# A change to a kernel

A Trainium2 kernel in raw Bass. Each change is traced through the code before it is run; then its result is given, and at the end why.

## The inputs

From the reference program:

~~~python
D_MODEL = 1024
BATCH = 1
SEQ = 256
DEPTH = 4
DEC_BATCH = 8
DEC_SEQ = 16
PAST_LEN = 128
CHUNK = 64
N_META = 16
N_MIXERS = 3
N_A = (DEPTH + N_MIXERS - 1) // N_MIXERS
N_B = (DEPTH + N_MIXERS - 2) // N_MIXERS
N_C = DEPTH // N_MIXERS
N_HEADS = 16
N_KV_HEADS = 4
HEAD_DIM = D_MODEL // N_HEADS
GROUP = N_HEADS // N_KV_HEADS
IDX_HEADS = 8
IDX_DIM = 64
TOP_K_MAX = 256
Q_BLOCK = 128
NEG_INF = -1e30
N_BUCKETS = 32
MAX_DISTANCE = 128
D_RNN = D_MODEL
LRU_BLOCKS = 4
LRU_BLOCK = D_RNN // LRU_BLOCKS
CONV_B = 4
LRU_C = 8.0
CONV_C = 3
D_FF = -(-8 * D_MODEL // (3 * 256)) * 256
RMS_EPS = 1e-6
kernel_name = "hybrid_dsa_rglru_shortconv_stream_step"
~~~

The reference program's inputs, by name, type and shape:

~~~text
x_prompt: float32 [1, 256, 1024]
x_sample: float32 [8, 16, 1024]
cache_k: float32 [2, 8, 128, 4, 64]
cache_v: float32 [2, 8, 128, 4, 64]
cache_kidx: float32 [2, 8, 128, 64]
state_h: float32 [1, 8, 1024]
state_conv_b: float32 [1, 8, 3, 1024]
state_conv_c: float32 [1, 8, 2, 1024]
meta_tokens: float32 [16, 1024]
rel_bias: float32 [32, 16]
norm_mix: float32 [4, 1024]
norm_ffn: float32 [4, 1024]
norm_final: float32 [1024]
a_wq: float32 [2, 1024, 1024]
a_wk: float32 [2, 1024, 256]
a_wv: float32 [2, 1024, 256]
a_wo: float32 [2, 1024, 1024]
a_wiq: float32 [2, 1024, 512]
a_wik: float32 [2, 1024, 64]
a_wiw: float32 [2, 1024, 8]
b_wy: float32 [1, 1024, 1024]
b_by: float32 [1, 1024]
b_wx: float32 [1, 1024, 1024]
b_bx: float32 [1, 1024]
b_conv_w: float32 [1, 4, 1024]
b_conv_b: float32 [1, 1024]
b_wr: float32 [1, 4, 256, 256]
b_br: float32 [1, 1024]
b_wi: float32 [1, 4, 256, 256]
b_bi: float32 [1, 1024]
b_lam: float32 [1, 1024]
b_wo: float32 [1, 1024, 1024]
b_bo: float32 [1, 1024]
c_win: float32 [1, 1024, 3072]
c_conv_w: float32 [1, 3, 1024]
c_wo: float32 [1, 1024, 1024]
f_wg: float32 [4, 1024, 2816]
f_wu: float32 [4, 1024, 2816]
f_wd: float32 [4, 2816, 1024]
~~~

## The kernel

This version passes the check below. Parts that the changes do not touch are left out, as marked.

~~~python
from contextlib import ExitStack
import numpy as np
import concourse.bass as bass
from concourse import mybir
F32 = mybir.dt.float32
F32R = mybir.dt.float32r
BF16 = mybir.dt.bfloat16
ALU = mybir.AluOpType
ACT = mybir.ActivationFunctionType
D = 1024
CH = D // 128
META, SEQ = 16, 256
NP_TOK = META + SEQ
NB, NQ, PAST = 8, 16, 128
T = NP_TOK + NB * NQ
S0 = NP_TOK
DEPTH, FF = 4, 2816
FCH = FF // 128
HEADS, KVH, HD = 16, 4, 64
IH = 8
CHUNK = 64
EPS = 1e-6
KEYS_S = PAST + NQ
KEYS_A = META + 2 * CHUNK
KEYS_B = NP_TOK
TOPK_P, TOPK_S = 64, 36
ROUNDS_P = TOPK_P // 8
PAD_S = -TOPK_S % 8
ROUNDS_S = (TOPK_S + PAD_S) // 8
REL = NP_TOK - 1
RELW = REL + 128
TAKEN, INADM, DUMMY = -2.0 ** 127, -2.0 ** 126, 2.0 ** 126
MASKED = -1e30
RING = 4
AHEAD = 2
U_ATTN, U_REC, U_CONV, U_FFN = 25, 28, 32, 44 + 24
MIX = [U_ATTN, U_REC, U_CONV, U_ATTN]
UNIT0 = [sum(MIX[:l]) + l * U_FFN for l in range(DEPTH)]
NU = UNIT0[3] + MIX[3] + U_FFN
T_ATTN, T_REC, T_CONV, T_FFN = 25, 8 + 8 + 8, 24 + 8, 44 + 8
MIXT = [T_ATTN, T_REC, T_CONV, T_ATTN]
TILE0 = [sum(MIXT[:l]) + l * T_FFN for l in range(DEPTH)]
REC = [("x", 0), ("x", 1), ("y", 0), ("x", 2), ("x", 3), ("g", 0), ("y", 1), ("x", 4), ("x", 5), ("g", 1), ("y", 2),
       ("x", 6), ("x", 7), ("g", 2), ("y", 3), ("g", 3), ("y", 4), ("y", 5), ("y", 6), ("y", 7)]
def rec_unit(kind, m):
    k = REC.index((kind, m))
    return k, sum(1 for kd, _ in REC[:k] if kd != "g")
(P_NMIX, P_NFFN, P_NFIN, P_BY, P_BX, P_CW, P_CB, P_BR, P_BI, P_LAM, P_BO, P_CC) = (
    0, 4, 8, 9, 10, 11, 15, 16, 17, 18, 19, 20)
NPAR = 23
C_ID, C_DUP, C_D16, C_BSEL = 0, 128, 256, 272
NCONST = 280
BUCKET_FROM = [0, 1, 2, 3, 4, 5, 6, 7, 8, 12, 16, 23, 32, 46, 64, 91]
def bucket_runs():
    ends = BUCKET_FROM[1:] + [REL + 1]
    runs = []
    for b, (lo, hi) in enumerate(zip(BUCKET_FROM, ends)):
        runs.append((REL - hi + 1, hi - lo, b))
        if b and lo < 128:
            runs.append((REL + lo, min(hi, 128) - lo, 16 + b))
    return runs
XC_P, XC_S = 3 + NP_TOK, 3 + NQ
XCW = XC_P + NB * XC_S
CC_P, CC_S = 2 + NP_TOK, 2 + NQ
CCW = CC_P + NB * CC_S
def core_items():
    quads = []
    for gp in range(2):
        for t in range(2):
            for gi in range(2):
                quads.append([("prompt", gp, (t, gi, r)) for r in range(4)])
    for gp in range(2):
        for half in range(2):
            quads.append([("sample", gp, 4 * half + b) for b in range(4)])
    quads.append([("meta", gp, 0) for gp in range(2)])
    return quads
def program(nc, w_all, x_t, params, consts, rel_t, st_b, st_h, st_c, ck_t, cki_t, cv,
            y_t, k_t, v_t, ki_t, h_o, cb_o, cc_o):
    ctx = ExitStack()
    with ctx:
        cursor = [nc.sbuf_base if not callable(nc.sbuf_base) else nc.sbuf_base()]
        cursor[0] = (cursor[0] + 63) // 64 * 64
        def at(name, shape, dt, offset):
            return nc.alloc_sbuf_tensor_at(name, shape, dt, offset=offset)
        def size(shape, dt):
            n = int(np.prod(shape[1:])) * (2 if dt == BF16 else 4)
            return (n + 31) // 32 * 32
        def sb(name, shape, dt=F32):
            t = at(name, shape, dt, cursor[0])
            cursor[0] += size(shape, dt)
            return t
        class Region:
            def __init__(self, start, nbytes):
                self.at, self.end = start, start + nbytes
            def sb(self, name, shape, dt=F32):
                t = at(name, shape, dt, self.at)
                self.at += size(shape, dt)
                assert self.at <= self.end, (name, self.at - self.end)
                return t
        def sem(name):
            return ctx.enter_context(nc.semaphore(name))
# ... lines 102 to 130 left out
        R = Region(rh, hbytes)
# ... lines 132 to 147 left out
        R = Region(rb, buf_bytes)
# ... lines 149 to 158 left out
        R = Region(ra, buf_bytes)
        pt = [[R.sb(f"pt{s}{i}", [128, 512]) for i in range(3)] for s in range(2)]
        v_n = R.sb("v_n", [16, NB, 256])
        R = Region(rtemp, 4 * T * 4)
        NL = 5
# ... lines 164 to 167 left out
        R = Region(rh, hbytes)
# ... lines 169 to 177 left out
        R = Region(rh, hbytes)
# ... lines 179 to 183 left out
        bank = [ctx.enter_context(nc.psum_tensor(f"bank{n}", [128, 512], F32)) for n in range(8)]
        scratch = nc.dram_tensor("rel_scratch", (HEADS, 128, RELW), F32, kind="Internal").ap()
# ... lines 186 to 228 left out
        gate_out = sem("gate_out")
        th_ready, decays = sem("th_ready"), sem("decays")
        q_ready, sqrt_ready = sem("q_ready"), sem("sqrt_ready")
        h0_ready, xs_ready = sem("h0_ready"), sem("xs_ready")
# ... lines 233 to 238 left out
        NIT = [sum(len(quads[q]) for q in u) for u in use]
        QB = [0, len(use[0])]
        IB = [0, NIT[0]]
        def key_tiles(kind, t=0):
            if kind == "prompt":
                return [(0, META, "act"), (META, 128, "dve")] + ([(META + 128, 128, "act")] if t else [])
            if kind == "sample":
                return [(0, 128, "dve"), (128, NQ, "act")]
            return [(0, META, "act")]
        def kt_of(q):
            kind, _, what = quads[q][0]
            return key_tiles(kind, what[0] if kind == "prompt" else 0)
        def pt_counts(a, upto):
            n = {"act": 0, "dve": 0}
            for aa in range(a + 1):
                for j, q in enumerate(use[aa]):
                    if aa < a or j < upto:
                        for kt in kt_of(q):
                            n[kt[2]] += 1
            return n["act"], n["dve"]
        def o_group(a, j):
            kind = quads[use[a][j]][0][0]
            if kind == "prompt" and j % 2 == 0:
                return None
            return (j // 2 if kind == "prompt" else 4 + j - 8)
        NO = [9, 8]
        OB = [0, 9]
        def aff(i, k, c):
            return c if i is None else i * k + c
        C0 = [0, 0, 0, META]
        LAYER_OF_A = [0, 3]
        FED_MIX = []
        n = 0
        FED = []
# ... lines 273 to 286 left out
        OUTS = [5, 5 + 2, 5 + 2 + 1, 5 + 2 + 1 + 5]
        def out_views(a, j, dst):
            kind, gp, what = quads[use[a][j]][0]
            og = o_group(a, j)
            ps = bank[5 + og % 2]
            if kind == "prompt":
                c = META + 128 * what[0]
                return ps[:, 0:512].rearrange("p (r q) -> p r q", r=4), dst[:, 4 * gp:4 * gp + 4, c:c + 128]
            if kind == "sample":
                c = S0 + NQ * what
                return (ps[:, 0:256].rearrange("p (b r q) -> p r b q", b=4, r=4),
                        dst[:, 4 * gp:4 * gp + 4, c:c + 64].rearrange("p r (b q) -> p r b q", b=4))
            return ps[:, 0:128].rearrange("p (r q) -> p r q", r=8), dst[:, :, 0:META]
        block = ctx.enter_context(nc.Block())
        @block.sync
        def _(sp):
            def load(i, u, k):
                s = u % RING
                if u >= RING:
                    sp.wait_ge(lo_ready, aff(i, k, u - RING + 1))
                src = w_all[u] if i is None else w_all[bass.ds(i * k + u, 1)].rearrange("o p n -> (o p) n")
                sp.dma_start(raw[:, s, :], src).then_inc(raw_in[s], 16)
            for u in range(RING):
# ... lines 310 to 321 left out
        def _(pool):
# ... lines 323 to 325 left out
            def load_core(a):
                pool.dma_start(bias_p[:], bass.AP(scratch.tensor, offset=REL - (META + 128),
                                                  ap=[[RELW - 1, 128], [128 * RELW, HEADS], [1, NP_TOK]])).then_inc(in_bias, 16)
                for pr in range(2):
                    pool.dma_start(bias_s[:, pr, :], bass.AP(scratch.tensor, offset=8 * pr * 128 * RELW + REL - PAST,
                                   ap=[[128 * RELW, 8], [RELW - 1, NQ], [1, KEYS_S]])).then_inc(in_bias, 16)
                    pool.dma_start(bias_m[:, pr, :], bass.AP(scratch.tensor, offset=8 * pr * 128 * RELW + REL,
                                   ap=[[128 * RELW, 8], [RELW - 1, NQ], [1, META]])).then_inc(in_bias, 16)
                pool.dma_start(v_c[:], cv[a]).then_inc(in_bias, 16)
            def load_keys(a):
                pool.dma_start(ki_s[0:64, :, 0:PAST], cki_t[a]).then_inc(in_cache, 16)
                pool.dma_start(ki_s[64:128, :, 0:PAST], cki_t[a]).then_inc(in_cache, 16)
                for pr in range(2):
                    pool.dma_start(k_s[:, :, pr, 0:PAST], ck_t[a][:, pr]).then_inc(in_cache, 16)
            def squares(n, m, tile):
                if tile is not None:
                    pool.wait_ge(evacuated, tile + 1)
                if m == 0:
                    if n:
                        pool.wait_ge(ss_done, n)
                    pool.tensor_tensor(sqsum[:], x[:, m, :], x[:, m, :], ALU.mult).then_inc(acc_ready, 1)
                else:
                    pool.wait_ge(acc_ready, CH * n + m)
                    pool.tensor_tensor(sq[:], x[:, m, :], x[:, m, :], ALU.mult).then_inc(sq_ready, 1)
                    pool.wait_ge(sq_ready, (CH - 1) * n + m)
                    pool.tensor_tensor(sqsum[:], sqsum[:], sq[:], ALU.add).then_inc(acc_ready, 1)
            def histories(rows, first, step_, width, n):
                v = rows[:, :, first - width:first]
                return bass.AP(v.tensor, offset=v.offset, ap=[list(v.ap[0]), list(v.ap[1]), [step_, n], [1, width]])
            def recurrent(l):
                pool.wait_ge(unit_used, UNIT0[l])
                pool.memset(xe[:, :, 0:3], 0.0).then_inc(rows_set, 1)
                pool.wait_ge(in_small, 64)
                pool.tensor_copy(xe[:, :, XC_P:XCW].rearrange("p c (b w) -> p c b w", b=NB)[:, :, :, 0:3], stb[:]).then_inc(rows_set, 1)
                pool.wait_ge(rows_set, 2)
                def tap(m):
                    pool.wait_ge(xb_ready, 2 * m + 2)
                    if m >= 2:
                        pool.wait_ge(conv_ready, m - 1)
                    n = XCW - 3
                    pool.tensor_scalar(cv1[:, m % 2, 0:n], xe[:, m, 0:n], par[:, P_CW, m:m + 1], par[:, P_CB, m:m + 1],
                                       ALU.mult, ALU.add).then_inc(tap_ready, 1)
                def low(m):
                    pool.wait_ge(conv_hi, m + 1)
                    pool.tensor_tensor(b_lo[:, m, :], xc[:, m, :], b_hi[:, m, :].bitcast(F32), ALU.subtract).then_inc(xc_fed, 1)
                def restart(m):
                    pool.wait_ge(decays, 2 * m + 2)
                    first = a_r[:, m, S0:T].rearrange("p (b q) -> p b q", b=NB)[:, :, 0]
                    pool.tensor_tensor(h0a[:, m, :], first, sth[:, m, :], ALU.mult).then_inc(h0_ready, 1)
                    pool.wait_ge(h0_ready, 2 * m + 1)
                    pool.memset(first, 0.0).then_inc(h0_ready, 1)
                def scale(m):
                    pool.wait_ge(sqrt_ready, m + 1)
                    pool.tensor_tensor(xc[:, m, :], xc[:, m, :], qq[:, m, :], ALU.mult).then_inc(xs_ready, 1)
                def merge(m):
                    pool.wait_ge(tail, 3 * m + 3)
                    pool.wait_ge(gelu_ready, m + 1)
                    pool.tensor_tensor(y_b[:, m, :], y_b[:, m, :], qq[:, m, :], ALU.mult).then_inc(yh_ready, 1)
                for m in range(0, 6, 2):
                    tap(m)
                    tap(m + 1)
                    low(m)
                    low(m + 1)
                for m in range(4):
                    restart(m)
                tap(6)
                tap(7)
                low(6)
                scale(0)
                scale(1)
                low(7)
                pool.tensor_copy(hist_b[:], histories(xe, XC_P, XC_S, 3, 1 + NB)).then_inc(hist, 1)
                scale(2)
                scale(3)
                for m in range(4):
                    merge(m)
                for m in range(4, 8):
                    restart(m)
                scale(4)
                scale(5)
                merge(4)
                scale(6)
                merge(5)
                scale(7)
                merge(6)
                merge(7)
                pool.wait_ge(hist, 1)
                pool.dma_start(cb_o, hist_b[:]).then_inc(out_sem, 16)
                pool.dma_start(h_o, h_last).then_inc(out_sem, 16)
            for m in range(CH):
                if m % 2 == 0:
                    pool.wait_ge(in_x[m // 2], 16)
                squares(0, m, None)
            pool.wait_ge(in_rel, 16)
            runs = bucket_runs()
            for c, n, b in runs:
                pool.tensor_copy(rel_row[:, c:c + n], rel_sb[:, b:b + 1].to_broadcast([16, n])).then_inc(pool_set, 1)
            pool.wait_ge(pool_set, 3 + len(runs))
            pool.dma_start(scratch, rel_row[:].rearrange("h (o w) -> h o w", o=1).to_broadcast([HEADS, 128, RELW])).then_inc(rel_out, 16)
            load_keys(0)
            pool.wait_ge(rel_out, 16)
            load_core(0)
            for l in range(DEPTH):
                if l in LAYER_OF_A:
                    a = LAYER_OF_A.index(l)
                    if a:
                        pool.wait_ge(unit_used, UNIT0[l])
                        pool.memset(w_blk[:], 0.0).then_inc(pool_set, 1)
                        load_keys(a)
                        load_core(a)
                    pool.wait_ge(aux_ready, 3 * a + 1)
                    pool.dma_start(ki_t[a], kiw[0:64, :]).then_inc(out_sem, 16)
                    pool.wait_ge(evacuated, TILE0[l] + 9)
                    pool.dma_start(k_t[a][:, :, 0:NP_TOK], k_p[:]).then_inc(out_sem, 16)
                    for pr in range(2):
                        pool.dma_start(k_t[a][:, pr, NP_TOK:T].rearrange("p (b q) -> p b q", b=NB),
                                       k_s[:, :, pr, PAST:KEYS_S]).then_inc(out_sem, 16)
                    pool.dma_start(v_t[a], v_f[:]).then_inc(out_sem, 16)
                    pool.wait_ge(vt_ready, 2 * (a + 1))
                    for b in range(NB):
                        pool.dma_start(v_n[:, b, :], v_tok[NQ * b:NQ * b + NQ, 2, :]).then_inc(in_vnew, 16)
                if l == 1:
                    recurrent(l)
                if l == 2:
                    pool.wait_ge(conv_ready, 3 * CH)
                    pool.tensor_copy(hist_c[:], histories(ce, CC_P, CC_S, 2, 1 + NB)).then_inc(hist, 1)
# ... lines 452 to 460 left out
        def _(pe):
            def unit(i, u, k, blocks, rhs, c0, ps, first, last, fed_from=None, cols=128, off=0, done=True):
# ... lines 463 to 466 left out
                for n, (b, kc) in enumerate(blocks):
                    if fed_from is not None:
                        pe.wait_ge(fed, fed_from + kc + 1)
                    wh, wl = (w[:, s, b * 128:b * 128 + cols] for w in (w_hi, w_lo))
# ... lines 471 to 475 left out
            def bank_free(i, k, tile):
                if tile >= 4:
                    pe.wait_ge(evacuated, aff(i, k, tile - 3))
            full = [(b, b) for b in range(8)]
            def sum_squares(n):
                pe.wait_ge(acc_ready, CH * (n + 1))
                if n == 0:
                    pe.wait_ge(pool_set, 1)
                pe.matmul(bank[4][:, 0:T], ones[:], sqsum[:], start=True, stop=True).then_inc(ss_done, 1)
            def project(l, u0, t0, n4, rhs, c0, fed_from, norm=None):
                if norm is not None:
                    for j in range(4):
                        bank_free(None, 0, t0 + j)
# ... lines 489 to 497 left out
            def ffn(l):
                u0, t0 = UNIT0[l] + MIX[l], TILE0[l] + MIXT[l]
                project(l, u0, t0, 44 // 4, (a_hi, a_lo), C0[l], FED[l]["ffn"], 2 * l + 1)
                u0, t0 = u0 + 44, t0 + 44
                with pe.Fori(0, 2) as i:
                    for j in range(4):
                        bank_free(i, 4, t0 + j)
                        for w in range(3):
                            blocks = [(b, 8 * w + b) for b in range(8) if 8 * w + b < FCH]
                            unit(i, u0 + 3 * j + w, 12, blocks, (h_hi, h_lo), C0[l], bank[(t0 + j) % 4],
                                 w == 0, w == 2, FED[l]["hid"] if j == 0 else None)
            def attention(l, a):
# ... lines 510 to 513 left out
                def proj(j, cols=128):
                    bank_free(None, 0, t0 + j)
                    unit(None, u0 + j, 0, full, inp, 0, bank[(t0 + j) % 4], True, True,
                         f if j == 0 else None, cols)
# ... lines 518 to 542 left out
                def score_bank(r):
                    r += 24 * a
                    if r >= 2:
                        pe.wait_ge(relu_done, r - 1)
                    return bank[6 + r % 2]
                def stream_sum(b):
                    pe.wait_ge(relu_done, 24 * a + 6 * (b // 2) + 4 + b % 2 + 1)
                    pe.matmul(bank[4][:, 0:KEYS_S], w_blk[:, b, :], relu_s[b % 2][:], start=(b == 0),
                              stop=(b == NB - 1)).then_inc(wsum_done, 1)
# ... lines 552 to 590 left out
                def stream_q(gp, b, base):
                    return q_s[base:base + 64, gp, b].rearrange("p r q -> p (r q)")
                def logits(n):
                    kind, gp, what = items[n]
                    N = IB[a] + n
                    if n >= 3:
                        pe.wait_ge(lg_ready, N - 2)
                    ps = lbank[n % 3]
                    if kind == "prompt":
                        t, gi, r = what
                        keys, base, c = (KEYS_A, KEYS_B)[t], 64 * gi, META + 128 * t
                        pe.matmul(ps[:, 0:keys], ident_b[:], mask[t][:, 0:keys], start=True, stop=False)
                        mm = pe.matmul(ps[:, 0:keys], q_t[base:base + 64, 4 * gp + r, c - META:c - META + 128],
                                       k_p[base:base + 64, gp, 0:keys], start=False, stop=True)
                    elif kind == "sample":
                        b = what
                        pe.matmul(ps[:, 0:KEYS_S], sel_b[:, b, :], mask[2][:, 0:KEYS_S], start=True, stop=True)
                        for gi in range(2):
# ... lines 609 to 675 left out
            def recurrent(l):
                u0, t0, f = UNIT0[l], TILE0[l], FED[l]
                for k, (kind, m) in enumerate(REC):
                    if kind == "g":
                        pe.wait_ge(xc_fed, 2 * m + 2)
# ... lines 681 to 694 left out
            def conv(l):
                u0, t0, f = UNIT0[l], TILE0[l], FED[l]
                project(l, u0, t0, 6, (a_hi, a_lo), 0, f["in"], 2 * l)
                project(l, u0 + 24, t0 + 24, 2, (b_hi, b_lo), 0, f["v"])
# ... lines 699 to 708 left out
        def _(act):
# ... lines 710 to 717 left out
            def split(i, k, u):
                if i is None and u >= NU:
                    return
                s = u % RING
                if u >= RING:
                    act.wait_ge(unit_used, aff(i, k, u - RING + 1))
                act.wait_ge(raw_in[s], aff(i, 4 * k, 16 * (u // RING + 1)))
                nc.scalar.activation(w_hi[:, s, :], raw[:, s, :], ACT.Copy).then_inc(hi_ready, 1)
            def normed(n, m, tile, dst, g):
                if tile is not None:
                    act.wait_ge(evacuated, tile + 1)
                nc.scalar.activation(dst[:, m, :], x[:, m, :], ACT.Copy, scale=par[:, g, m:m + 1]).then_inc(xhi, 1)
            tables = [-1]
            def table(func):
                tables[0] += 1
                nc.scalar.activation(warm[:, tables[0]:tables[0] + 1], ones[:, 0:1], func)
            def rms(n):
                if n == 0:
                    act.wait_ge(pool_set, 2)
                table(ACT.Sqrt)
                act.wait_ge(ss_done, n + 1)
                nc.scalar.activation(std[:], bank[4][:, 0:T], ACT.Sqrt, bias=eps_c[:], scale=1.0 / D).then_inc(std_ready, 1)
            def residual(l, u_end, tile, dst, g):
                for m in range(CH):
                    for u in range(u_end[m][0], u_end[m][1]):
                        split(None, 0, u + AHEAD)
                    if dst is not None:
                        normed(None, m, tile + m, dst, g)
            def ffn(l):
                u0, t0, c0 = UNIT0[l] + MIX[l], TILE0[l] + MIXT[l], C0[l]
                rms(2 * l + 1)
                act.wait_ge(out_sem, 16 * OUTS[l])
                table(ACT.Silu)
                with act.Fori(0, FCH // 2) as i:
                    for j in range(2):
                        split(i, 4, u0 + 2 * j + AHEAD)
                        split(i, 4, u0 + 2 * j + 1 + AHEAD)
                        act.wait_ge(evacuated, aff(i, 4, t0 + 2 * j + 1))
                        nc.scalar.activation(silu_s[:, c0:T], gate_s[:, c0:T], ACT.Silu).then_inc(silu_ready, 1)
# ... lines 757 to 762 left out
            def attention(l, a):
                u0, t0 = UNIT0[l], TILE0[l]
                rms(2 * l)
                for j in range(5):
                    split(None, 0, u0 + j + AHEAD)
                for k in range(4):
                    split(None, 0, u0 + 5 + k + AHEAD)
                    for n in range(6):
                        r = 24 * a + 6 * k + n
# ... lines 772 to 785 left out
                for m in range(8):
                    split(None, 0, u0 + 9 + m + AHEAD)
                items = [it for q in use[a] for it in quads[q]]
                ends = np.cumsum([len(quads[q]) for q in use[a]]) - 1
                if a == 0:
                    act.wait_ge(set_up, 1)
                    nc.scalar.activation(small[:, 2, :], small[:, 1, :], ACT.Exp, scale=-1.0).then_inc(set_up, 1)
                for n in range(len(items) + 8):
                    if n < len(items):
                        kind, gp, what = items[n]
                        keys = (KEYS_A, KEYS_B)[what[0]] if kind == "prompt" else KEYS_S if kind == "sample" else META
                        N = IB[a] + n
                        act.wait_ge(lg_ready, N + 1)
                        b8 = n % 8
                        nc.scalar.activation(lg[n % NL][:, 0:keys], lg[n % NL][:, 0:keys], ACT.Exp, bias=nmx[:, b8:b8 + 1],
                                             scale=-1.0, accum_out=esum[:, b8:b8 + 1]).then_inc(ex_done, 1)
                    for j, e in enumerate(ends):
                        if int(e) + 2 == n:
                            first = True
                            for i, (c, keys, who) in enumerate(kt_of(use[a][j])):
# ... lines 806 to 809 left out
                                    if QB[a] + j >= 2 and j >= 2:
                                        act.wait_ge(pv_done, QB[a] + j - 1)
                                    first = False
                                w = 128 * len(quads[use[a][j]])
                                nc.scalar.activation(pt[j % 2][i][0:keys, 0:w], bank[2 + i][0:keys, 0:w], ACT.Copy).then_inc(pt_act, 1)
                        if int(e) + 5 == n and o_group(a, j) is not None:
                            og = o_group(a, j)
                            act.wait_ge(pv_done, QB[a] + j + 1)
                            if og == 0:
                                act.wait_ge(out_sem, 16 * OUTS[l])
                            src, dst = out_views(a, j, b_hi)
                            nc.scalar.activation(dst, src, ACT.Copy).then_inc(o_hi, 1)
                residual(l, [(u0 + 17 + m, u0 + 18 + m) for m in range(CH)], t0 + 17, a_hi, P_NFFN + l)
            def recurrent(l):
                u0, t0 = UNIT0[l], TILE0[l]
                c4, nc4 = par2[:, 2, :], par2[:, 3, :]
                def gelu(m):
                    act.wait_ge(evacuated, t0 + rec_unit("y", m)[1] + 1)
                    nc.scalar.activation(y_b[:, m, :], y_b[:, m, :], ACT.Gelu_apprx_tanh, bias=par[:, P_BY, m:m + 1]).then_inc(gelu_ready, 1)
                def biased(m):
                    act.wait_ge(evacuated, t0 + rec_unit("x", m)[1] + 1)
                    for v in (xe[:, m, 3:XC_P], xe[:, m, XC_P:XCW].rearrange("p (b w) -> p b w", b=NB)[:, :, 3:XC_S]):
                        nc.scalar.activation(v, v, ACT.Identity, bias=par[:, P_BX, m:m + 1]).then_inc(xb_ready, 1)
                def high(m):
                    act.wait_ge(conv_ready, m + 1)
                    nc.scalar.activation(b_hi[:, m, :], xc[:, m, :], ACT.Copy).then_inc(conv_hi, 1)
                def gate(w):
                    act.wait_ge(unit_used, u0 + rec_unit("g", w)[0] + 1)
                    for half in range(2):
                        m = 2 * w + half
                        for g, dst in enumerate((a_r, ti)):
                            nc.scalar.activation(dst[:, m, :], bank[4 + 2 * half + g][:, 0:T], ACT.Tanh, bias=par2[:, g, m:m + 1],
                                                 scale=0.5).then_inc(gate_out, 1)
                    for m in (2 * w, 2 * w + 1):
                        act.wait_ge(gate_out, 2 * m + 1)
                        nc.scalar.activation(th[:, m, :], a_r[:, m, :], ACT.Tanh, bias=c4[:, m:m + 1],
                                             scale=c4[:, m:m + 1]).then_inc(th_ready, 1)
                def decay(m):
                    nc.scalar.activation(qq[:, m, :], a_r[:, m, :], ACT.Exp, bias=nc8[:, m:m + 1],
                                         scale=nc8[:, m:m + 1]).then_inc(decays, 1)
                    if m % 4 == 0:
                        act.wait_ge(th_ready, m + 4)
                    act.wait_ge(decays, 2 * m + 1)
                    nc.scalar.activation(a_r[:, m, :], a_r[:, m, :], ACT.Exp, bias=nc4[:, m:m + 1],
                                         scale=nc4[:, m:m + 1]).then_inc(decays, 1)
                def root(m):
                    act.wait_ge(q_ready, m + 1)
                    nc.scalar.activation(qq[:, m, :], qq[:, m, :], ACT.Sqrt, scale=0.25).then_inc(sqrt_ready, 1)
                def merged_high(m):
                    act.wait_ge(yh_ready, m + 1)
                    nc.scalar.activation(b_hi[:, m, :], y_b[:, m, :], ACT.Copy).then_inc(hy_hi, 1)
                nc8 = par2[:, 4, :]
                behind = [[(biased, 0)], [(biased, 1), (high, 0)], [(high, 1)], [(biased, 2), (gelu, 0)],
                          [(biased, 3), (high, 2)], [(high, 3), (gate, 0)], [(gelu, 1)], [(biased, 4)],
                          [(biased, 5), (high, 4)], [(high, 5), (gate, 1)], [(decay, m) for m in range(4)],
                          [(biased, 6)] + [(root, m) for m in range(4)], [(biased, 7), (high, 6)], [(high, 7), (gate, 2)],
                          [(gelu, 2), (gelu, 3), (merged_high, 0)],
                          [(gate, 3), (merged_high, 1)] + [(decay, m) for m in range(4, 8)],
                          [(merged_high, 2)] + [(root, m) for m in range(4, 8)], [(merged_high, 3), (gelu, 4), (gelu, 5)],
                          [(gelu, 6), (merged_high, 4)], [(gelu, 7), (merged_high, 5), (merged_high, 6), (merged_high, 7)]]
                for k in range(len(REC)):
                    split(None, 0, u0 + k + AHEAD)
                    if k == 0:
                        rms(2 * l)
                        table(ACT.Gelu_apprx_tanh)
                    for what, m in behind[k]:
                        what(m)
                residual(l, [(u0 + 20 + m, u0 + 21 + m) for m in range(CH)], t0 + 16, a_hi, P_NFFN + l)
            def conv(l):
                u0, t0 = UNIT0[l], TILE0[l]
                rms(2 * l)
                for m in range(CH):
                    for j in range(3):
                        split(None, 0, u0 + 3 * m + j + AHEAD)
                    act.wait_ge(gated, m + 1)
                    nc.scalar.activation(b_hi[:, m, :], hid_s[:], ACT.Copy).then_inc(conv_hi, 1)
                residual(l, [(u0 + 24 + m, u0 + 25 + m) for m in range(CH)], t0 + 24, a_hi, P_NFFN + l)
            act.wait_ge(in_par, 16)
            for m in range(CH):
                if m < AHEAD:
                    split(None, 0, m)
                if m % 2 == 0:
                    act.wait_ge(in_x[m // 2], 16)
                normed(None, m, None, a_hi, P_NMIX)
            attention(0, 0)
            ffn(0)
            recurrent(1)
            ffn(1)
            conv(2)
            ffn(2)
            attention(3, 1)
            ffn(3)
            rms(8)
        @block.vector
        def _(dve):
            steps = [0]
            def chain(ins):
                steps[0] += 1
                ins.then_inc(step, 1)
                dve.wait_ge(step, steps[0])
            def split(i, k, u):
                if i is None and u >= NU:
                    return
                s = u % RING
                dve.wait_ge(hi_ready, aff(i, k, u + 1))
                nc.vector.tensor_tensor(w_lo[:, s, :], raw[:, s, :], w_hi[:, s, :].bitcast(F32), ALU.subtract).then_inc(lo_ready, 1)
            nhi = [0]
            def normed(m, src_hi, dst, g):
                nhi[0] += 1
                dve.wait_ge(xhi, nhi[0])
                nc.vector.scalar_tensor_tensor(out=dst[:, m, :], in0=x[:, m, :], scalar=par[:, g, m:m + 1],
                                               in1=src_hi[:, m, :].bitcast(F32), op0=ALU.mult, op1=ALU.subtract).then_inc(fed, 1)
            def rms(n):
                dve.wait_ge(std_ready, n + 1)
                nc.vector.reciprocal(rstd[:], std[:]).then_inc(rstd_ready, 1)
                dve.wait_ge(rstd_ready, n + 1)
            def scaled(dst, ps, c0=0, rows=128, src=None):
                src = ps[0:rows, 0:T - c0] if src is None else src
                return nc.vector.tensor_tensor(dst, src, rstd[0:rows, c0:T], ALU.mult)
            def residual(l, u_end, tile, c0, dst, g, bias=None):
                for m in range(CH):
                    lo, hi = u_end[m]
                    for u in range(lo, hi):
                        split(None, 0, u + AHEAD)
                    dve.wait_ge(unit_used, hi)
                    ps = bank[(tile + m) % 4][:, 0:T - c0]
                    xm = x[:, m, c0:T]
                    if bias is None:
                        nc.vector.tensor_tensor(xm, ps, xm, ALU.add).then_inc(evacuated, 1)
                    else:
                        nc.vector.scalar_tensor_tensor(out=xm, in0=ps, scalar=bias[:, m:m + 1], in1=xm,
                                                       op0=ALU.add, op1=ALU.add).then_inc(evacuated, 1)
                    if dst is not None:
                        normed(m, dst[0], dst[1], g)
            def ffn(l):
                u0, t0, c0 = UNIT0[l] + MIX[l], TILE0[l] + MIXT[l], C0[l]
                rms(2 * l + 1)
                with dve.Fori(0, FCH // 2) as i:
                    for j in range(2):
                        split(i, 4, u0 + 2 * j + AHEAD)
                        split(i, 4, u0 + 2 * j + 1 + AHEAD)
                        dve.wait_ge(unit_used, aff(i, 4, u0 + 2 * j + 1))
                        scaled(gate_s[:, c0:T], bank[(t0 + 2 * j) % 4], c0).then_inc(evacuated, 1)
# ... lines 953 to 965 left out
            def attention(l, a):
# ... lines 967 to 969 left out
                def tile(j):
                    split(None, 0, u0 + j + AHEAD)
                    dve.wait_ge(unit_used, u0 + j + 1)
                    return bank[(t0 + j) % 4]
                scaled(kiw[0:72, :], tile(0), rows=72).then_inc(evacuated, 1)
                def indexer_q(j):
                    ps = tile(1 + j)
                    nc.vector.tensor_tensor(qi_t[:, j, :], ps[:, META:S0], rstd[:, META:S0], ALU.mult)
                    nc.vector.tensor_tensor(qi_s[:, :, j, :], streams(ps[:, S0:T]), streams(rstd[:, S0:T]), ALU.mult).then_inc(evacuated, 1)
# ... lines 979 to 1027 left out
                    def queries(dst, src, r):
                        return nc.vector.scalar_tensor_tensor(out=dst, in0=src, scalar=HD ** -0.5, in1=r, op0=ALU.mult, op1=ALU.mult)
# ... lines 1030 to 1058 left out
                def logits(n):
                    kind, gp, what = items[n]
                    N = IB[a] + n
                    dve.wait_ge(lg_done, N + 1)
                    if n >= NL:
                        dve.wait_ge(tr_done, N - NL + 1)
                    if kind == "prompt":
                        t, gi, r = what
                        keys, off = ((KEYS_A, 128), (KEYS_B, 0))[t]
                        bias = bias_p[:, 4 * (2 * gp + gi) + r, off:off + keys]
# ... lines 1069 to 1074 left out
                def normalise(n):
                    kind, gp, what = items[n]
                    keys = (KEYS_A, KEYS_B)[what[0]] if kind == "prompt" else KEYS_S if kind == "sample" else META
                    dve.wait_ge(ex_done, IB[a] + n + 1)
                    b8 = n % 8
                    chain(nc.vector.reciprocal(rinv[:, b8:b8 + 1], esum[:, b8:b8 + 1]))
                    nc.vector.tensor_scalar(lg[n % NL][:, 0:keys], lg[n % NL][:, 0:keys], rinv[:, b8:b8 + 1], None,
                                            ALU.mult).then_inc(pn_ready, 1)
                for n in range(len(items) + 8):
# ... lines 1084 to 1087 left out
                    for j, e in enumerate(ends):
                        if e + 2 == n:
                            for i, (c, keys, who) in enumerate(kt_of(use[a][j])):
# ... lines 1091 to 1096 left out
                                nc.vector.tensor_copy(pt[j % 2][i][0:keys, 0:w], bank[2 + i][0:keys, 0:w]).then_inc(pt_dve, 1)
                        if e + 5 == n and o_group(a, j) is not None:
                            dve.wait_ge(o_hi, OB[a] + o_group(a, j) + 1)
                            src, dst = out_views(a, j, b_lo)
# ... lines 1101 to 1103 left out
            def recurrent(l):
                u0, t0 = UNIT0[l], TILE0[l]
                rows = lambda v: v.rearrange("p (b w) -> p b w", b=NB)
                def copy_out(k, kind, m):
                    if kind == "g":
                        return
                    dve.wait_ge(unit_used, u0 + k + 1)
                    ps = bank[(t0 + rec_unit(kind, m)[1]) % 4]
                    if kind == "y":
                        scaled(y_b[:, m, :], ps).then_inc(evacuated, 1)
                    else:
                        nc.vector.tensor_tensor(xe[:, m, 3:XC_P], ps[:, 0:S0], rstd[:, 0:S0], ALU.mult)
                        nc.vector.tensor_tensor(rows(xe[:, m, XC_P:XCW])[:, :, 3:XC_S], rows(ps[:, S0:T]), rows(rstd[:, S0:T]),
                                                ALU.mult).then_inc(evacuated, 1)
                def taps(m):
                    dve.wait_ge(tap_ready, m + 1)
                    n = XCW - 3
                    cw = lambda k: par[:, P_CW + k, m:m + 1]
                    cv = cv1[:, m % 2, :]
                    for k in (1, 2):
                        chain(nc.vector.scalar_tensor_tensor(out=cv[:, 0:n], in0=xe[:, m, k:k + n], scalar=cw(k),
                                                             in1=cv[:, 0:n], op0=ALU.mult, op1=ALU.add))
                    nc.vector.scalar_tensor_tensor(out=xc[:, m, 0:S0], in0=xe[:, m, 3:XC_P], scalar=cw(3), in1=cv[:, 0:S0],
                                                   op0=ALU.mult, op1=ALU.add)
                    nc.vector.scalar_tensor_tensor(out=rows(xc[:, m, S0:T]), in0=rows(xe[:, m, XC_P:XCW])[:, :, 3:XC_S], scalar=cw(3),
                                                   in1=rows(cv[:, XC_P:XCW])[:, :, 0:NQ], op0=ALU.mult, op1=ALU.add).then_inc(conv_ready, 1)
                def rest(m):
                    dve.wait_ge(th_ready, m + 1)
                    dve.wait_ge(decays, 2 * m + 1)
                    nc.vector.scalar_tensor_tensor(out=qq[:, m, :], in0=qq[:, m, :], scalar=1.0, in1=th[:, m, :],
                                                   op0=ALU.add, op1=ALU.mult).then_inc(q_ready, 1)
                def recur(m):
                    dve.wait_ge(xs_ready, m + 1)
                    u = xc[:, m, :]
                    nc.vector.scalar_tensor_tensor(out=u, in0=ti[:, m, :], scalar=1.0, in1=u, op0=ALU.add, op1=ALU.mult).then_inc(tail, 1)
                    dve.wait_ge(h0_ready, 2 * m + 2)
                    dve.wait_ge(tail, 3 * m + 1)
                    first = rows(xc[:, m, S0:T])[:, :, 0]
                    nc.vector.tensor_tensor(first, first, h0a[:, m, :], ALU.add).then_inc(tail, 1)
                    dve.wait_ge(tail, 3 * m + 2)
                    chain(nc.vector.tensor_tensor_scan(qq[:, m, :], a_r[:, m, :], u, 0.0, ALU.mult, ALU.add))
                    nc.vector.tensor_copy(small[:, 0:1, m], qq[:, m, S0 - 1:S0])
                    nc.vector.tensor_copy(small[:, 1:9, m], rows(qq[:, m, S0:T])[:, :, NQ - 1]).then_inc(tail, 1)
                def merged_low(m):
                    dve.wait_ge(hy_hi, m + 1)
                    nc.vector.tensor_tensor(b_lo[:, m, :], y_b[:, m, :], b_hi[:, m, :].bitcast(F32), ALU.subtract).then_inc(fed, 1)
                behind = [[], [(taps, 0)], [(taps, 1)], [], [(taps, 2)], [(taps, 3)], [], [], [(taps, 4)], [(taps, 5)], [],
                          [(rest, m) for m in range(4)], [(taps, 6)], [(taps, 7)], [(recur, 0), (recur, 1)],
                          [(recur, 2), (recur, 3), (merged_low, 0), (merged_low, 1)],
                          [(merged_low, 2)] + [(rest, m) for m in range(4, 8)], [(merged_low, 3), (recur, 4)],
                          [(recur, 5), (merged_low, 4)],
                          [(recur, 6), (merged_low, 5), (recur, 7), (merged_low, 6), (merged_low, 7)]]
                for k, (kind, m) in enumerate(REC):
                    split(None, 0, u0 + k + AHEAD)
                    if k == 0:
                        rms(2 * l)
                    copy_out(k, kind, m)
                    for what, c in behind[k]:
                        what(c)
                residual(l, [(u0 + 20 + m, u0 + 21 + m) for m in range(CH)], t0 + 16, 0, (a_hi, a_lo), P_NFFN + l, par[:, P_BO, :])
            def conv(l):
                u0, t0 = UNIT0[l], TILE0[l]
                rms(2 * l)
                nc.vector.memset(ce[:, :, 0:2], 0.0)
                rows = lambda v: v.rearrange("p (b w) -> p b w", b=NB)
                for m in range(CH):
                    nc.vector.tensor_copy(rows(ce[:, m, CC_P:CCW])[:, :, 0:2], stc[:, m, :, :])
                for m in range(CH):
                    for j, dst in enumerate((gate_s, up_s, cb_s)):
                        split(None, 0, u0 + 3 * m + j + AHEAD)
                        dve.wait_ge(unit_used, u0 + 3 * m + j + 1)
                        scaled(dst[:], bank[(t0 + 3 * m + j) % 4]).then_inc(evacuated, 1)
                    dve.wait_ge(evacuated, t0 + 3 * m + 3)
                    nc.vector.tensor_tensor(ce[:, m, 2:CC_P], gate_s[:, 0:S0], up_s[:, 0:S0], ALU.mult).then_inc(conv_ready, 1)
                    nc.vector.tensor_tensor(rows(ce[:, m, CC_P:CCW])[:, :, 2:CC_S], rows(gate_s[:, S0:T]), rows(up_s[:, S0:T]),
                                            ALU.mult).then_inc(conv_ready, 1)
                    dve.wait_ge(conv_ready, CH + 2 * m + 2)
                    n = CCW - 2
                    cw = lambda k: par[:, P_CC + k, m:m + 1]
                    chain(nc.vector.tensor_scalar(cc1[:, 0:n], ce[:, m, 0:n], cw(0), None, ALU.mult))
                    chain(nc.vector.scalar_tensor_tensor(out=cc1[:, 0:n], in0=ce[:, m, 1:1 + n], scalar=cw(1), in1=cc1[:, 0:n],
                                                         op0=ALU.mult, op1=ALU.add))
                    nc.vector.scalar_tensor_tensor(out=cc2[:, 0:S0], in0=ce[:, m, 2:CC_P], scalar=cw(2), in1=cc1[:, 0:S0],
                                                   op0=ALU.mult, op1=ALU.add)
                    chain(nc.vector.scalar_tensor_tensor(out=rows(cc2[:, S0:T]), in0=rows(ce[:, m, CC_P:CCW])[:, :, 2:CC_S], scalar=cw(2),
                                                         in1=rows(cc1[:, CC_P:CCW])[:, :, 0:NQ], op0=ALU.mult, op1=ALU.add))
                    if m:
                        dve.wait_ge(conv_hi, CH + m)
                    nc.vector.tensor_tensor(hid_s[:], cb_s[:], cc2[:], ALU.mult).then_inc(gated, 1)
                    dve.wait_ge(conv_hi, CH + m + 1)
                    nc.vector.tensor_tensor(b_lo[:, m, :], hid_s[:], b_hi[:, m, :].bitcast(F32), ALU.subtract).then_inc(fed, 1)
                residual(l, [(u0 + 24 + m, u0 + 25 + m) for m in range(CH)], t0 + 24, 0, (a_hi, a_lo), P_NFFN + l)
# ... lines 1196 to 1226 left out
            for m in range(CH):
                if m < AHEAD:
                    split(None, 0, m)
                if m % 2 == 0:
# ... lines 1231 to 1245 left out
HEAD_OF = [8 * (j // 4) + j % 4 + 4 * half for j in range(CH) for half in range(2)]
def _tiles(w):
    n = w.shape[1] // 128
    return w.reshape(8, 128, n, 128).transpose(2, 1, 0, 3).reshape(n, 128, 1024)
def _units(a):
    units = []
    for l in range(DEPTH):
# ... lines 1253 to 1259 left out
        elif l % 3 == 1:
            r, i = (a[n][s].reshape(4, 2, 128, 2, 128) for n in ("b_wr", "b_wi"))
            g = np.stack([r, i], 0).transpose(1, 3, 4, 0, 2, 5)
            of = {"x": _tiles(a["b_wx"][s]), "y": _tiles(a["b_wy"][s]), "g": g.reshape(4, 128, 1024)}
            units += [of[kind][m][None] for kind, m in REC] + [_tiles(a["b_wo"][s])]
        else:
            w = a["c_win"][s].reshape(D, 3, CH, 128)[:, [1, 2, 0]].transpose(0, 2, 1, 3).reshape(D, 3 * D)
# ... lines 1267 to 1273 left out
def _chunks(v):
    v = v.reshape(v.shape[:-1] + (CH, 128))
    return np.ascontiguousarray(np.moveaxis(v, -1, 0))
def kernel(**inputs):
# ... lines 1278 to 1310 left out
    args = {k: nc.dram_tensor(f"in_{k}", v.shape, mybir.dt.from_np(v.dtype), kind="ExternalInput").ap() for k, v in ins.items()}
    args |= {k: nc.dram_tensor(f"out_{k}", s, F32, kind="ExternalOutput").ap() for k, s in outs.items()}
# ... lines 1313 to 1328 left out
~~~

## The check

Each version is built for the chip and then run in the instruction-level simulator with its race detector on. The run must end, and the outputs must be finite and agree with the reference within bounds. A version can fail by a data race, a semaphore race, a deadlock, NaN or inf, wrong values, a read of memory that it has not written, or a refusal by the build. The simulator fills memory that was never written with NaN and refuses most reads of bytes that still belong to an earlier tile. The race detector takes semaphore waits and drains, with what follows from them, as order. Queue order serves between TensorE's matmuls and transposes, except in the row-tile case below; on another engine it does not order a compute instruction's write after an earlier compute instruction's read, whatever the distance. It also counts as data races, when nothing orders them, two engines on one PSUM bank and 32-partition quadrant, reads included; two matmuls from different row tiles of one tiling mode into one bank and quadrant; and two Pool instructions in which different Q7 cores both read or both write the same 16 partitions, the cores being counted from each operand's start partition. A wait on an engine's compute instruction covers its earlier compute instructions. Most reads of SBUF or PSUM bytes last written under another tensor's name are refused, padding included.

## Change 1, to the kernel above

~~~diff
--- before.py
+++ after.py
@@ -32,7 +32,7 @@
 TAKEN, INADM, DUMMY = -2.0 ** 127, -2.0 ** 126, 2.0 ** 126
 MASKED = -1e30
 RING = 4
-AHEAD = 2
+AHEAD = 3
 U_ATTN, U_REC, U_CONV, U_FFN = 25, 28, 32, 44 + 24
 MIX = [U_ATTN, U_REC, U_CONV, U_ATTN]
 UNIT0 = [sum(MIX[:l]) + l * U_FFN for l in range(DEPTH)]
@@ -40,8 +40,8 @@
 T_ATTN, T_REC, T_CONV, T_FFN = 25, 8 + 8 + 8, 24 + 8, 44 + 8
 MIXT = [T_ATTN, T_REC, T_CONV, T_ATTN]
 TILE0 = [sum(MIXT[:l]) + l * T_FFN for l in range(DEPTH)]
-REC = [("x", 0), ("x", 1), ("y", 0), ("x", 2), ("x", 3), ("g", 0), ("y", 1), ("x", 4), ("x", 5), ("g", 1), ("y", 2),
-       ("x", 6), ("x", 7), ("g", 2), ("y", 3), ("g", 3), ("y", 4), ("y", 5), ("y", 6), ("y", 7)]
+REC = [("x", 0), ("x", 1), ("x", 2), ("x", 3), ("x", 4), ("g", 0), ("x", 5), ("x", 6), ("g", 1), ("x", 7),
+       ("y", 0), ("g", 2), ("y", 1), ("g", 3), ("y", 2), ("y", 3), ("y", 4), ("y", 5), ("y", 6), ("y", 7)]
 def rec_unit(kind, m):
     k = REC.index((kind, m))
     return k, sum(1 for kd, _ in REC[:k] if kd != "g")
@@ -381,34 +381,14 @@
                     pool.wait_ge(tail, 3 * m + 3)
                     pool.wait_ge(gelu_ready, m + 1)
                     pool.tensor_tensor(y_b[:, m, :], y_b[:, m, :], qq[:, m, :], ALU.mult).then_inc(yh_ready, 1)
-                for m in range(0, 6, 2):
-                    tap(m)
-                    tap(m + 1)
-                    low(m)
-                    low(m + 1)
-                for m in range(4):
-                    restart(m)
-                tap(6)
-                tap(7)
-                low(6)
-                scale(0)
-                scale(1)
-                low(7)
+                for what, m in [(tap, 0), (tap, 1), (tap, 2), (low, 0), (tap, 3), (low, 1), (tap, 4), (low, 2), (low, 3), (tap, 5),
+                                (low, 4), (restart, 0), (tap, 6), (restart, 1), (low, 5), (tap, 7), (low, 6), (restart, 2),
+                                (restart, 3), (low, 7)] + [(scale, m) for m in range(4)]:
+                    what(m)
                 pool.tensor_copy(hist_b[:], histories(xe, XC_P, XC_S, 3, 1 + NB)).then_inc(hist, 1)
-                scale(2)
-                scale(3)
-                for m in range(4):
-                    merge(m)
-                for m in range(4, 8):
-                    restart(m)
-                scale(4)
-                scale(5)
-                merge(4)
-                scale(6)
-                merge(5)
-                scale(7)
-                merge(6)
-                merge(7)
+                for what in (restart, scale, merge):
+                    for m in range(0 if what is merge else 4, CH):
+                        what(m)
                 pool.wait_ge(hist, 1)
                 pool.dma_start(cb_o, hist_b[:]).then_inc(out_sem, 16)
                 pool.dma_start(h_o, h_last).then_inc(out_sem, 16)
@@ -859,19 +839,19 @@
                     act.wait_ge(yh_ready, m + 1)
                     nc.scalar.activation(b_hi[:, m, :], y_b[:, m, :], ACT.Copy).then_inc(hy_hi, 1)
                 nc8 = par2[:, 4, :]
-                behind = [[(biased, 0)], [(biased, 1), (high, 0)], [(high, 1)], [(biased, 2), (gelu, 0)],
-                          [(biased, 3), (high, 2)], [(high, 3), (gate, 0)], [(gelu, 1)], [(biased, 4)],
-                          [(biased, 5), (high, 4)], [(high, 5), (gate, 1)], [(decay, m) for m in range(4)],
-                          [(biased, 6)] + [(root, m) for m in range(4)], [(biased, 7), (high, 6)], [(high, 7), (gate, 2)],
-                          [(gelu, 2), (gelu, 3), (merged_high, 0)],
-                          [(gate, 3), (merged_high, 1)] + [(decay, m) for m in range(4, 8)],
-                          [(merged_high, 2)] + [(root, m) for m in range(4, 8)], [(merged_high, 3), (gelu, 4), (gelu, 5)],
-                          [(gelu, 6), (merged_high, 4)], [(gelu, 7), (merged_high, 5), (merged_high, 6), (merged_high, 7)]]
+                behind = [[(biased, 0)], [(biased, 1)], [(biased, 2), (high, 0)], [(biased, 3), (high, 1)],
+                          [(biased, 4), (high, 2)], [(gate, 0), (high, 3)], [(biased, 5), (high, 4), (decay, 0)],
+                          [(biased, 6), (decay, 1)], [(gate, 1), (high, 5)], [(biased, 7), (high, 6), (decay, 2)],
+                          [(decay, 3)], [(high, 7)] + [(root, m) for m in range(4)] + [(gate, 2)], [(decay, 4), (decay, 5)],
+                          [(gate, 3)], [(decay, 6), (decay, 7)], [(root, m) for m in range(4, 8)],
+                          [(gelu, m) for m in range(4)], [(gelu, 4), (merged_high, 0), (merged_high, 1), (gelu, 5)],
+                          [(merged_high, 2), (merged_high, 3), (gelu, 6), (merged_high, 4)],
+                          [(gelu, 7), (merged_high, 5), (merged_high, 6), (merged_high, 7)]]
                 for k in range(len(REC)):
                     split(None, 0, u0 + k + AHEAD)
                     if k == 0:
                         rms(2 * l)
-                        table(ACT.Gelu_apprx_tanh)
+                        table(ACT.Exp)
                     for what, m in behind[k]:
                         what(m)
                 residual(l, [(u0 + 20 + m, u0 + 21 + m) for m in range(CH)], t0 + 16, a_hi, P_NFFN + l)
@@ -1147,12 +1127,11 @@
                 def merged_low(m):
                     dve.wait_ge(hy_hi, m + 1)
                     nc.vector.tensor_tensor(b_lo[:, m, :], y_b[:, m, :], b_hi[:, m, :].bitcast(F32), ALU.subtract).then_inc(fed, 1)
-                behind = [[], [(taps, 0)], [(taps, 1)], [], [(taps, 2)], [(taps, 3)], [], [], [(taps, 4)], [(taps, 5)], [],
-                          [(rest, m) for m in range(4)], [(taps, 6)], [(taps, 7)], [(recur, 0), (recur, 1)],
-                          [(recur, 2), (recur, 3), (merged_low, 0), (merged_low, 1)],
-                          [(merged_low, 2)] + [(rest, m) for m in range(4, 8)], [(merged_low, 3), (recur, 4)],
-                          [(recur, 5), (merged_low, 4)],
-                          [(recur, 6), (merged_low, 5), (recur, 7), (merged_low, 6), (merged_low, 7)]]
+                behind = [[], [(taps, 0)], [(taps, 1)], [(taps, 2)], [(taps, 3)], [(taps, 4)], [], [(taps, 5)],
+                          [(taps, 6), (rest, 0), (rest, 1)], [], [(taps, 7), (rest, 2)], [(rest, 3)], [(recur, 0), (recur, 1)],
+                          [(recur, 2), (recur, 3), (rest, 4), (rest, 5)], [], [(rest, 6), (rest, 7)],
+                          [(recur, 4), (recur, 5)], [(recur, 6), (recur, 7)], [(merged_low, m) for m in range(4)],
+                          [(merged_low, m) for m in range(4, 8)]]
                 for k, (kind, m) in enumerate(REC):
                     split(None, 0, u0 + k + AHEAD)
                     if k == 0:
~~~

### Trace

1. The diff in order.
 - `AHEAD = 2` becomes 3. It is used by every `split` on ACT and DVE and by the startup test `if m < AHEAD`. It touches `raw`, `w_hi`, `w_lo` (4 slots), `hi_ready`, `lo_ready`, `unit_used` and `raw_in`.
 - `REC` is reordered. This affects the unit and tile index of x, y and g, banks 0 to 3 by tile, banks 4 to 7 for gates, and the weight order in `_units`.
 - The Pool sequence in `recurrent` is reordered: `tap`, `low`, `restart`, `scale`, `merge`, and the `hist_b` copy.
 - ACT's `behind` is rewritten and the table preload becomes `ACT.Exp`.
 - DVE's `behind` is rewritten.

2. Ring depth. In stage u, ACT now splits unit u+3. Its wait `act.wait_ge(unit_used, aff(i, k, u - RING + 1))` becomes unit_used >= u, so units up to u-1 are used. For u+3 = 4, slot 0 is rewritten after `unit_used` 1, and unit 0 was the slot's last user. DVE's `w_lo` write waits `hi_ready` u+4, which follows ACT's wait. The reload of `raw` waits `lo_ready`. For every slot, overwriting stays behind the read.

3. Does the stronger wait stall the layers before the recurrent one? Startup splits units 0, 1 and 2, and layer 0 stage 0 then splits 3, so no index is skipped. In `ffn`, j=0 splits u0+3 and u0+4, and the second waits for unit u0 to be used. That unit's weights were split three units earlier. At j=1, u0+6 waits for unit u0+2, whose bank needs only a tile from the previous trips. The residual loop splits L+3 at its last m, waiting for L-1, which PE has issued before L. The `Fori` splits do not reach past `NU`, since 24 units follow the 44. In `attention`, k=1 waits for unit u0+5. The place of that projection among the scores is left out, so nothing is concluded from it.

4. New indices. `REC` places x0..x4 at k=0..4, g0 at 5, x5 at 6, x6 at 7, g1 at 8, x7 at 9, y0 at 10, g2 at 11, y1 at 12, g3 at 13, and y2..y7 at 14..19. `rec_unit` gives tiles 0..7 to x and 8..15 to y. `REC` still has 20 units with 16 tiles. The host lays out weights by `for kind, m in REC`, and DVE takes its bank from `rec_unit`, so weights and banks move together.

5. Recurrent stages 0 to 4 across engines.
 - k=0: ACT `biased(0)` waits for tile 0, evacuated by DVE stage 0.
 - k=1: DVE `taps(0)` needs `tap_ready` 1. Pool `tap(0)` needs `xb_ready` 2, which `biased(0)` gave.
 - k=2: ACT `high(0)` needs `conv_ready` 1, from `taps(0)`. DVE `taps(1)` needs Pool `tap(1)`, with `xb_ready` 4.
 - k=3: DVE `taps(2)` needs Pool `tap(2)`, which needs `xb_ready` 6 and `conv_ready` 1. Both are present.
 - k=4: ACT `high(2)` needs `conv_ready` 3. DVE `taps(3)` needs `tap(3)`, behind `low(0)`, which needs `conv_hi` 1 from k=2.
 These stages make progress, and `cv1[:, m % 2]` is guarded by `conv_ready` m-1.

6. Stage 5. ACT runs `gate(0)` with `act.wait_ge(unit_used, u0 + rec_unit("g", w)[0] + 1)`, that is u0+6. PE's g0 waits `xc_fed` 2, from `low(0)` and `low(1)`. `low(1)` needs `conv_hi` 2, given at k=3. The gate therefore runs. It writes `a_r` and `ti` for m=0 and 1, then `th` for m=0 and 1, each with `.then_inc(th_ready, 1)`. Afterwards `th_ready` is 2. `high(3)` needs `conv_ready` 4, from `taps(3)`.

7. Stage 6. ACT's list is `[(biased, 5), (high, 4), (decay, 0)]`. `biased(5)` needs tile 5, from x5 at k=6; DVE reaches it after `taps(4)`, which needs `xb_ready` 10 from k=4. `high(4)` needs `conv_ready` 5, given by the same `taps(4)`. `decay(0)` first issues an Exp into `qq[:, 0, :]`, making `decays` 1. Then comes `if m % 4 == 0: act.wait_ge(th_ready, m + 4)`, so for m=0 it waits for `th_ready` >= 4.

8. Who can supply counts 3 and 4? The printed increment of `th_ready` is inside ACT's `gate(w)`, two per call, and DVE's `rest` only waits on it. `gate(1)` stands in ACT's stage 8, behind this wait in the same instruction stream. The Trainium skill's architecture page gives each engine its own instruction stream, and a blocked wait there keeps the later `gate(1)` from issuing. Before the change, `decay(0)` stood at stage 10 and `gate(1)` at stage 9, so the count was 4 by then. No hunk edits the body of `decay`, so the condition on `m % 4` still stands. The wait is never met.

9. Does another engine release it? DVE passes stage 6, then stage 7 splits unit 10 and waits `hi_ready` for it, which ACT has not issued. Pool reaches `tap(5)` and `low(4)`, then `restart(0)`, which waits `decays` 2 while ACT holds it at 1. PE can use weights split up to u0+9 but not u0+10. None of them increments `th_ready`.

10. The same wait in the second half: `decay(4)` stands in stage 12 and waits `th_ready` 8, while gates 0, 1 and 2 give 6 and `gate(3)` stands in stage 13. This is a second stop of the same form, were the first absent.

11. Remaining places. Pool's `scale` and `merge` keep their waits on `sqrt_ready`, `tail` and `gelu_ready`. The `hist_b` copy follows `tap(7)`, whose `xb_ready` 16 covers all rows of `xe`. The `ACT.Exp` preload writes one `warm` column, and the number of `table` calls is unchanged.

12. Weighing. The ring change keeps its order in the printed lines, and the early recurrent stages run. The self-wait of `decay(0)` holds on every schedule, in layer 1 after layer 0 has gone through. No race or wrong value was found ahead of it. The forecast is a deadlock, with ACT at `th_ready` >= 4 and the count at 2.

Verdict before the run: it deadlocks (chance of passing: 2 in 100).

### Result

The version deadlocked.

~~~text
DeadlockException: Deadlock detected!
simulate(): machine quiescent with 54 timeline(s) still parked — deadlock:
  core 0 I-10630: parked on SemWait { wait: SyncWait { sync_type: semaphore, id: 105, ant_name: Some("lo_ready"), wait_mode: sem_ge_reg, wait_value: None, wait_reg: Some("SP_tmp_157") }, receive_overhead_ns: 0 }
  core 0 I-2700: parked on SemWait { wait: SyncWait { sync_type: semaphore, id: 105, ant_name: Some("lo_ready"), wait_mode: sem_ge_imm, wait_value: Some(104), wait_reg: None }, receive_overhead_ns: 29 }
~~~

## Trying a fix

Steps 7 to 10 found it. The `lo_ready` wait for 104 fits PE at unit 103, k=10, since `UNIT0[1]` is 93; DVE has split through 102. `decay(m)` needs only its own `th` read finished, count m+1, which also mends `decay(4)`.

~~~diff
--- before.py
+++ after.py
@@ -828,6 +828,5 @@
                     nc.scalar.activation(qq[:, m, :], a_r[:, m, :], ACT.Exp, bias=nc8[:, m:m + 1],
                                          scale=nc8[:, m:m + 1]).then_inc(decays, 1)
-                    if m % 4 == 0:
-                        act.wait_ge(th_ready, m + 4)
+                    act.wait_ge(th_ready, m + 1)
                     act.wait_ge(decays, 2 * m + 1)
                     nc.scalar.activation(a_r[:, m, :], a_r[:, m, :], ACT.Exp, bias=nc4[:, m:m + 1],
~~~

`decay(0)` and `decay(1)` now need counts 1 and 2, both from `gate(0)`; each later pair follows its gate in the same way. Every in-place Exp on `a_r[:, m, :]` still waits for the Tanh that read it. Following the later stages, each `rest`, `root`, `recur` and `merge` finds its counts. The remaining risk is a left-out PE wait before the gates, or a second fault in layers 2 and 3 that the stop hid. A pass is likely. Chance of passing: 88 in 100.

The patched version passed the check.

The run confirms that the wait for `m + 1` removes the stop, and that layers 1 to 3 hold no second fault that the check finds; the patched version was not run on a chip. The patch cures the fault: each in-place Exp on `a_r[:, m, :]` still waits for the Tanh that read it. It gives up nothing of the change. `decay(4)` uses the same line, so no other place needs mending. The `REC`, `AHEAD` and `behind` hunks were tested only together.

## Why change 1 failed

The code decides this case: a wait must not stand ahead of an increment that it needs and that only the same instruction stream supplies. Before the change, the batched count `m + 4` was safe only because both gates of a group of four stood ahead of that group's first `decay`.

A chip would hang too: the Trainium skill's page on debugging hangs lists unsatisfiable semaphore waits as a usual cause. Not run there.

The trace in hindsight. The forecast was right. Step 8 decided it, on the counts of steps 6 and 7. Step 9's stop at u0+10 agrees with the `lo_ready` value of 104 in the message, which does not name the waiting engine. Step 3's doubt about the projection among the scores rested on left-out lines; the run got past layer 0, since the parked value lies in layer 1. Layer 3 was not reached by this run, but the patched version keeps the same `AHEAD` and passed. Step 9's claim about TensorE rests on the left-out wait in `unit`. The second stop of step 10, `decay(4)` waiting for 8 with 6 present, was never reached; in the patched version that wait is for 5, so it is gone.

To carry over. When calls are reordered or interleaved within one engine's stream, check every wait whose count only that stream supplies against the increments that the stream has issued before it in the new order. A batched wait such as `m + 4` needs this most, because it asks for increments beyond those of its own `m`.
